# Start the first two output-projection slabs inside the last group's attention tail, with their inputs cut from on-chip tiles

A Trainium2 kernel in raw Bass, reviewed for correctness before it was run.

## The reference

~~~python
import jax, jax.numpy as jnp
from jax import lax
import numpy as np
D_MODEL = 2048
BATCH = 1
SEQ = 512
DEPTH = 1
D_MIX = D_MODEL
HEAD_DIM = 64
RWKV_WIDTH = D_MIX // 2
FOX_WIDTH = D_MIX - RWKV_WIDTH
RWKV_HEADS = RWKV_WIDTH // HEAD_DIM
FOX_HEADS = FOX_WIDTH // HEAD_DIM
DECAY_LORA = max(32, int(round(1.8 * D_MODEL ** 0.5 / 32)) * 32)
ICLR_LORA = max(32, int(round(1.8 * D_MODEL ** 0.5 / 32)) * 32)
GATE_LORA = max(32, int(round(0.6 * D_MODEL ** 0.8 / 32)) * 32)
RWKV_COLS = 3 * RWKV_WIDTH + DECAY_LORA + ICLR_LORA + GATE_LORA
FOX_COLS = 3 * FOX_WIDTH + FOX_HEADS
N_IN = RWKV_COLS + FOX_COLS
D_FF = -(-(8 * D_MODEL) // (3 * 256)) * 256
PLE_DIM = 256
BLOCK_Q = 128
RMS_EPS = 1e-6
GN_EPS = 64e-5
kernel_name = "rwkv7_fox_hybrid_layer"
def rmsnorm(x, g, eps=RMS_EPS):
    xf = x.astype(jnp.float32)
    y = xf * lax.rsqrt(jnp.mean(xf * xf, axis=-1, keepdims=True) + eps)
    return (y * g.astype(jnp.float32)).astype(x.dtype)
def token_shift(u):
    return jnp.pad(u, ((0, 0), (1, 0), (0, 0)))[:, :-1]
def rwkv7_scan(r, w, k, v, kk, a):
    b, s, h, n = r.shape
    seq_first = lambda t: jnp.swapaxes(t, 0, 1)
    def step(state, inp):
        r_t, w_t, k_t, v_t, kk_t, a_t = inp
        sa = jnp.einsum('bhvk,bhk->bhv', state, -kk_t)
        state = (state * w_t[:, :, None, :]
                 + sa[..., None] * (kk_t * a_t)[:, :, None, :]
                 + v_t[..., None] * k_t[:, :, None, :])
        y_t = jnp.einsum('bhvk,bhk->bhv', state, r_t)
        return state, y_t
    state0 = jnp.zeros((b, h, n, n), jnp.float32)
    _, y = lax.scan(step, state0, tuple(seq_first(t) for t in (r, w, k, v, kk, a)))
    return seq_first(y)
def rwkv7_mix(u, mu, w0, w2, a0, a2, g2, k_k, k_a, r_k, lnx_g, lnx_b):
    b, s, _ = u.shape
    u = (u + (token_shift(u) - u) * mu).astype(jnp.float32)
    r, k, v, xw, xa, xg = jnp.split(
        u, np.cumsum([RWKV_WIDTH, RWKV_WIDTH, RWKV_WIDTH, DECAY_LORA, ICLR_LORA]).tolist(), axis=-1)
    w_log = -jax.nn.softplus(-(w0 + jnp.tanh(xw) @ w2)) - 0.5
    decay = jnp.exp(-jnp.exp(w_log))
    a = jax.nn.sigmoid(a0 + xa @ a2)
    g = jax.nn.sigmoid(xg) @ g2
    heads = lambda t: t.reshape(b, s, RWKV_HEADS, HEAD_DIM)
    kk = heads(k * k_k)
    kk = kk / jnp.maximum(jnp.linalg.norm(kk, axis=-1, keepdims=True), 1e-12)
    k = k * (1.0 + (a - 1.0) * k_a)
    rh, kh, vh = heads(r), heads(k), heads(v)
    y = rwkv7_scan(rh, heads(decay), kh, vh, kk, heads(a))
    mean = jnp.mean(y, axis=-1, keepdims=True)
    var = jnp.mean(jnp.square(y - mean), axis=-1, keepdims=True)
    y = ((y - mean) * lax.rsqrt(var + GN_EPS)).reshape(b, s, RWKV_WIDTH) * lnx_g + lnx_b
    bonus = jnp.sum(rh * kh * r_k, axis=-1, keepdims=True) * vh
    y = (y + bonus.reshape(b, s, RWKV_WIDTH)) * g
    return y
def fox_mix(u, q_norm_g, k_norm_g, fgate_b):
    b, s, _ = u.shape
    q, k, v, f_raw = jnp.split(u, [FOX_WIDTH, 2 * FOX_WIDTH, 3 * FOX_WIDTH], axis=-1)
    heads = lambda t: t.reshape(b, s, FOX_HEADS, HEAD_DIM).astype(jnp.float32)
    q = rmsnorm(heads(q), q_norm_g)
    k = rmsnorm(heads(k), k_norm_g)
    v = heads(v)
    log_f = jax.nn.log_sigmoid(f_raw.astype(jnp.float32) + fgate_b)
    c = jnp.cumsum(log_f, axis=1).transpose(0, 2, 1)
    scale = HEAD_DIM ** -0.5
    outs = []
    for blk in range(s // BLOCK_Q):
        s0, s1 = blk * BLOCK_Q, (blk + 1) * BLOCK_Q
        scores = jnp.einsum('bqhd,bkhd->bhqk', q[:, s0:s1], k[:, :s1]) * scale
        bias = c[:, :, s0:s1, None] - c[:, :, None, :s1]
        causal = jnp.arange(s1)[None, :] <= (s0 + jnp.arange(BLOCK_Q))[:, None]
        scores = jnp.where(causal, scores + bias, -jnp.inf)
        probs = jax.nn.softmax(scores, axis=-1)
        outs.append(jnp.einsum('bhqk,bkhd->bqhd', probs, v[:, :s1]))
    return jnp.concatenate(outs, axis=1).reshape(b, s, FOX_WIDTH)
def setup_inputs(seed: int = 0) -> dict:
    key = jax.random.key(seed)
    ks = jax.random.split(key, 32)
    nrm = lambda k, shape, sc: jax.random.normal(k, shape, jnp.float32) * sc
    uni = lambda k, shape, lo, hi: jax.random.uniform(k, shape, jnp.float32, lo, hi)
    L = DEPTH
    return {
        "x": nrm(ks[0], (BATCH, SEQ, D_MODEL), 1.0),
        "p": nrm(ks[1], (DEPTH, BATCH, SEQ, PLE_DIM), 1.0),
        "attn_norm_g": 1.0 + nrm(ks[2], (L, D_MODEL), 0.02),
        "w_in": nrm(ks[3], (L, D_MODEL, N_IN), D_MODEL ** -0.5),
        "shift_mu": uni(ks[4], (L, RWKV_COLS), 0.0, 1.0),
        "w0": uni(ks[5], (L, RWKV_WIDTH), -6.0, 1.0),
        "w2": nrm(ks[6], (L, DECAY_LORA, RWKV_WIDTH), 0.5 * DECAY_LORA ** -0.5),
        "a0": nrm(ks[7], (L, RWKV_WIDTH), 0.1),
        "a2": nrm(ks[8], (L, ICLR_LORA, RWKV_WIDTH), 0.5 * ICLR_LORA ** -0.5),
        "g2": nrm(ks[9], (L, GATE_LORA, RWKV_WIDTH), GATE_LORA ** -0.5),
        "k_k": 0.85 + nrm(ks[10], (L, RWKV_WIDTH), 0.05),
        "k_a": 1.0 + nrm(ks[11], (L, RWKV_WIDTH), 0.05),
        "r_k": nrm(ks[12], (L, RWKV_HEADS, HEAD_DIM), 0.1),
        "lnx_g": 1.0 + nrm(ks[13], (L, RWKV_WIDTH), 0.02),
        "lnx_b": nrm(ks[14], (L, RWKV_WIDTH), 0.02),
        "q_norm_g": 1.0 + nrm(ks[15], (L, HEAD_DIM), 0.02),
        "k_norm_g": 1.0 + nrm(ks[16], (L, HEAD_DIM), 0.02),
        "fgate_b": uni(ks[17], (L, FOX_HEADS), 1.0, 6.0),
        "w_out": nrm(ks[18], (L, D_MIX, D_MODEL), D_MIX ** -0.5),
        "ffn_norm_g": 1.0 + nrm(ks[19], (L, D_MODEL), 0.02),
        "w_gate": nrm(ks[20], (L, D_MODEL, D_FF), D_MODEL ** -0.5),
        "w_up": nrm(ks[21], (L, D_MODEL, D_FF), D_MODEL ** -0.5),
        "w_down": nrm(ks[22], (L, D_FF, D_MODEL), D_FF ** -0.5),
        "ple_proj": nrm(ks[23], (L, PLE_DIM, D_MODEL), PLE_DIM ** -0.5),
        "ple_norm_g": 1.0 + nrm(ks[24], (L, D_MODEL), 0.02),
        "ple_gate_norm_g": 1.0 + nrm(ks[25], (L, D_MODEL), 0.02),
        "ple_gate_w": nrm(ks[26], (L, D_MODEL, D_MODEL), D_MODEL ** -0.5),
        "ple_gate_b": nrm(ks[27], (L, D_MODEL), 0.02),
    }
def reference(x, p, attn_norm_g, w_in, shift_mu, w0, w2, a0, a2, g2, k_k, k_a, r_k,
              lnx_g, lnx_b, q_norm_g, k_norm_g, fgate_b, w_out, ffn_norm_g, w_gate,
              w_up, w_down, ple_proj, ple_norm_g, ple_gate_norm_g, ple_gate_w, ple_gate_b):
    h = x
    for i in range(DEPTH):
        u = rmsnorm(h, attn_norm_g[i]) @ w_in[i]
        u_rwkv, u_fox = u[..., :RWKV_COLS], u[..., RWKV_COLS:]
        y_rwkv = rwkv7_mix(u_rwkv, shift_mu[i], w0[i], w2[i], a0[i], a2[i], g2[i],
                           k_k[i], k_a[i], r_k[i], lnx_g[i], lnx_b[i])
        y_fox = fox_mix(u_fox, q_norm_g[i], k_norm_g[i], fgate_b[i])
        y = jnp.concatenate([y_rwkv, y_fox], axis=-1).astype(h.dtype)
        h = h + y @ w_out[i]
        hn = rmsnorm(h, ffn_norm_g[i])
        h = h + (jax.nn.silu(hn @ w_gate[i]) * (hn @ w_up[i])) @ w_down[i]
        e = rmsnorm(p[i] @ ple_proj[i], ple_norm_g[i])
        gate = jax.nn.sigmoid(rmsnorm(h, ple_gate_norm_g[i]) @ ple_gate_w[i] + ple_gate_b[i])
        h = h + gate * e
    return h
_drawn_inputs = setup_inputs
def setup_inputs(seed=0):
    import zlib
    import numpy as np
    out = dict(_drawn_inputs(seed))
    spreads = {}
    factors = {'attn_norm_g': 3.745,
     'w2': 6.316,
     'a0': 3.718,
     'k_k': 24.826,
     'k_a': 2.961,
     'lnx_g': 46.332,
     'lnx_b': 49.682,
     'q_norm_g': 8.0,
     'k_norm_g': 8.0,
     'ffn_norm_g': 4.532,
     'ple_norm_g': 56.64,
     'ple_gate_norm_g': 64.0,
     'ple_gate_b': 64.0}
    for name, (base, spread) in spreads.items():
        noise = np.random.default_rng([zlib.crc32(name.encode()), seed]).standard_normal(out[name].shape)
        drawn = base * np.exp(spread * noise) if base else spread * noise
        out[name] = __import__('jax').numpy.asarray(drawn.astype(out[name].dtype))
    for name, factor in factors.items():
        out[name] = (out[name] * factor).astype(out[name].dtype)
    return out
~~~

## The kernel before

This version passed the check below.

Parts that the change does not touch are left out, as marked.

~~~python
from contextlib import ExitStack
import math
import concourse.bass as bass
from concourse import mybir
F32 = mybir.dt.float32
F32R = mybir.dt.float32r
BF16 = mybir.dt.bfloat16
U32 = mybir.dt.uint32
ALU = mybir.AluOpType
ACT = mybir.ActivationFunctionType
AX = mybir.AxisListType
P = 128
SEQ = 512
D_MODEL = 2048
KT = D_MODEL // P
HALF = KT // 2
TT = SEQ // P
HD = 64
GROUPS = 4
GH = 4
LORA = 96
LORA_SLABS = 4
GROUP_SLABS = 12
IN_SLABS = LORA_SLABS + GROUPS * GROUP_SLABS
OUT_SLABS = D_MODEL // P
D_FF = 5632
CHUNKS = 4
CF = D_FF // P // CHUNKS
DOWN_HALVES = (6, CF - 6)
N_OUT = IN_SLABS
N_FFN = N_OUT + OUT_SLABS
CHUNK_SLABS = 2 * CF + OUT_SLABS
N_PROJ = N_FFN + CHUNKS * CHUNK_SLABS
PROJ_SLABS = 2
PROJ_TILES = 8
N_GATE = N_PROJ + PROJ_SLABS
TILE_GATE = N_PROJ + PROJ_SLABS * PROJ_TILES
LEVELS = 6
ROUND_AT, SUBTRACT_AT = ((0, 8), (0, 3)), ((0, 8), (2, 4))
ITEMS_START, ITEM_STEPS = 5, 5
PARTS = {"scores": 0, "exp": 1, "scale": 2, "turn": 7, "values": 9}
R0_STAGES, Y0_STAGES, U_STAGE, Y_STAGE, TURN_STAGE = (7, 9), (11, 13), 18, 19, 23
STAGES = 24
NORM_X, NORM_FFN, NORM_GATE, NORM_E = 1, 2, 3, 4
DECAY = math.exp(-0.5)
RMS_EPS, GN_EPS = 1e-6, 64e-5
C_ID, C_ONE, C_BLK, C_STRICT, C_INCL, C_LEVEL, C_COL = [P * i for i in (0, 1, 2, 3, 4, 5, 5 + LEVELS + 1)]
PAR = {}
# ... lines 49 to 51 left out
N_PAR = sum(w for _, w in PAR.values())
MU_K, MU_R, MU_V, K_K, K_A, R_K, W0, A0, LN_G, LN_B = range(10)
NG_PAR = 10
# ... lines 55 to 57 left out
def layer(nc, d):
    sems = {}
    def S(name):
        if name not in sems:
            sems[name] = nc.alloc_semaphore(name)
# ... lines 63 to 72 left out
    f32 = lambda name, shape: nc.dram_tensor(name, shape, F32)
# ... lines 74 to 161 left out
    LM = sb("LM", [P, 2, 2, 2, P])
    RM = sb("RM", [P, 2, 2, 2, P])
# ... lines 164 to 171 left out
    psum = [nc.alloc_psum_tensor(f"bank{i}", [P, SEQ], F32) for i in range(8)]
# ... lines 173 to 181 left out
    CB_RMS, CB_GN, CB_KK, CB_ZERO = range(4)
# ... lines 183 to 286 left out
    def pe_finish(pe, s, kt, gp):
# ... lines 288 to 290 left out
        if s == 0 and kt in (4, 6):
# ... lines 292 to 296 left out
            else:
                pe.wait_ge(S("y_rwkv_ready"), 2 * gp + 1)
            for k in range(2):
                last = nc.tensor.matmul(aux[:], g2_t[:, k, tok(ft)], sig_g[:, k, :], start=k == 0, stop=k == 1)
            last.then_inc(S("g_done"), 1)
    def attention_item(s, kt, part):
        st = KT * s + kt - ITEMS_START - PARTS[part]
        return st // ITEM_STEPS if st % ITEM_STEPS == 0 and 0 <= st < 4 * TT * ITEM_STEPS else None
    def pe_attention(pe, s, kt, gp):
        q = attention_item(s, kt, "scores")
        if q is not None:
# ... lines 308 to 321 left out
            nc.tensor.matmul(bank[:, tok(i)], id16[:, 0:P], id16[:, P:2 * P],
                             start=False, stop=True, skip_group_check=True).then_inc(S("scores_done"), 1)
        q = attention_item(s, kt, "turn")
        if q is not None:
# ... lines 326 to 337 left out
        if q is not None and q % TT == TT - 1:
# ... lines 339 to 343 left out
            if j == 2:
                pe.wait_ge(S("o_ready"), 2 * gp + 1)
            for kb in range(TT):
                last = nc.tensor.matmul(b7[hp(j), kb * P:SEQ], fv_tok[:, kb, j * HD:(j + 1) * HD],
# ... lines 348 to 360 left out
    def pe_recurrence(pe, s, kt, g):
# ... lines 362 to 383 left out
        if k == 3:
            pe.wait_ge(S("R_ready"), 2 * g + 2)
            pe.wait_ge(S("bk_tok_ready"), b + 1)
            grams(b6, R_t, tt, 0).then_inc(S("RM_done"), 1)
        if k == 4:
            if tt == 0 and later:
                pe.wait_ge(S("o_ready"), 2 * g)
            grams(b7, R_t, tt, 1).then_inc(S("RM_done"), 1)
        if k == 5:
            pe.wait_ge(S("TT0_ready"), b + 1)
# ... lines 394 to 473 left out
    def act_rwkv_prep(act, s, kt, g):
# ... lines 475 to 502 left out
        if kind == 2 and kt == 5:
            act.wait_ge(S("bonus_done"), f + 1)
            if not (isinstance(g, int) and g == 0):
                act.wait_ge(S("y_plus_bonus"), 2 * g)
            nc.scalar.activation(bonus[:, ft, :], aux[:], ACT.Copy).then_inc(S("bonus_ready"), 1)
        if s == 3 and kt == 5:
            act_values(act, g, 0)
# ... lines 510 to 517 left out
    def act_fox_prep(act, s, kt, g):
# ... lines 519 to 521 left out
        if 0 <= c < 4 and kt == 2:
            act.wait_ge(tile_evacuated, LORA_SLABS + GROUP_SLABS * g + s)
            nc.scalar.activation(t1[:], u_t[:, 1:SEQ + 1], ACT.Square).then_inc(S("fox_square_ready"), 1)
        if 0 <= c < 4 and kt == 5:
# ... lines 526 to 530 left out
        if c == 4 and kt == 5:
            act_fox_values(act, 2 * g, 0)
    def act_finish(act, s, kt, gp):
        if s == 0 and kt == 2:
            act_fox_values(act, 2 * gp + 1, 1)
    def act_attention(act, s, kt, gp):
        q = attention_item(s, kt, "exp")
        if q is not None:
# ... lines 539 to 555 left out
    def act_recurrence(act, s, kt, g):
# ... lines 557 to 559 left out
        if k == 0:
            act.wait_ge(S("bk_turned"), b + 1)
            if tt > 0:
                act.wait_ge(S("state_step_done"), 3 * g + tt)
            nc.scalar.activation(bk_tok[:], v4(b6), ACT.Copy).then_inc(S("bk_tok_ready"), 1)
        if k == 5:
            act.wait_ge(S("T0_done"), b + 1)
            nc.scalar.activation(T_inv[:], v4(b3), ACT.Copy).then_inc(S("T_ready"), 1)
        if 6 <= k < 6 + 2 * LEVELS and (k - 6) % 2 == 0:
            m = (k - 6) // 2 + 1
            act.wait_ge(S("X_done"), LEVELS * b + m)
            nc.scalar.activation(X_t[:], v4(b4), ACT.Copy).then_inc(S("X_ready"), 1)
        if k == R0_STAGES[1]:
            act.wait_ge(S("R0_done"), b + 1)
            nc.scalar.activation(R0_t[:], b7[:, 0:GH * HD], ACT.Copy).then_inc(S("R0_ready"), 1)
        if k == U_STAGE:
            act.wait_ge(S("U_done"), b + 1)
            nc.scalar.activation(U_t[:], b7[:, GH * HD:2 * GH * HD], ACT.Copy).then_inc(S("U_ready"), 1)
        if k == Y_STAGE:
            act.wait_ge(S("y_stats_ready"), b + 1)
# ... lines 580 to 587 left out
    def evacuate(dve, n, par2):
        dve.wait_ge(weights_used, 2 * n + 2)
        return nc.vector.tensor_tensor(u_t[:, 1:SEQ + 1], psum[par2][:], rstd_x[:], ALU.mult)
    def dve_arrival_rwkv(dve, s, g):
# ... lines 592 to 598 left out
        if s == 1 and not (isinstance(g, int) and g == 0):
            dve.wait_ge(S("fox_v_turned"), 2 * g)
        evacuate(dve, n, (s - 1) % 2).then_inc(tile_evacuated, 1)
        if kind == 1:
            dve.wait_ge(S("K_ready"), f + 1)
        if kind == 2:
            dve.wait_ge(S("bonus_done"), f + 1)
        dve.wait_ge(tile_evacuated, n + 1)
        nc.vector.tensor_tensor(t1[:], u_t[:, 0:SEQ], u_t[:, 1:SEQ + 1], ALU.subtract).then_inc(S("shift_ready"), 1)
        if s == 1:
            dve.wait_ge(S("g_par_landed"), 16 * (g + 1))
# ... lines 610 to 616 left out
        if kind == 1:
            if ft == 0 and not (isinstance(g, int) and g == 0):
                dve.wait_ge(S("y_rwkv_stored"), 32 * g)
            nc.vector.scalar_tensor_tensor(out=R_t[:, ft, :], in0=t1[:], scalar=gp_col(MU_R),
                                           in1=u_t[:, 1:SEQ + 1], op0=ALU.mult, op1=ALU.add
# ... lines 622 to 625 left out
            dve.wait_ge(S("rk_ready"), f + 1)
            nc.vector.tensor_tensor(R_t[:, ft, :], R_t[:, ft, :], d_t[:], ALU.mult).then_inc(S("R_ready"), 1)
        if kind == 2:
            nc.vector.scalar_tensor_tensor(out=t2[:], in0=t1[:], scalar=gp_col(MU_V), in1=u_t[:, 1:SEQ + 1],
# ... lines 630 to 677 left out
    def dve_arrival_fox(dve, s, g):
# ... lines 679 to 683 left out
        if c == 5:
            dve.wait_ge(S("fox_v_turned"), 2 * g + 1)
        evacuate(dve, n, (s - 1) % 2).then_inc(tile_evacuated, 1)
    def dve_fox_prep(dve, s, kt, g):
        c = s - 7
        if 0 <= c < 4 and kt == 6:
# ... lines 690 to 695 left out
            ins.then_inc(S("fox_qk_ready"), 1)
    def dve_finish(dve, s, kt, gp):
        if s == 0 and kt in (4, 6):
            ft = (kt - 4) // 2
            dve.wait_ge(S("g_done"), 2 * gp + ft + 1)
            dve.wait_ge(S("y_plus_bonus"), 2 * gp + ft + 1)
            nc.vector.tensor_tensor(R_t[:, ft, :], R_t[:, ft, :], aux[:], ALU.mult).then_inc(S("y_rwkv_ready"), 1)
    def dve_attention(dve, s, kt, gp):
        q = attention_item(s, kt, "scores")
        if q is not None:
# ... lines 706 to 714 left out
        if q is not None and q % (2 * TT) == 2 * TT - 1:
            j = q // TT
            dve.wait_ge(S("pv_done"), 4 * gp + j + 1)
            if j == 1:
                dve.wait_ge(S("o_stored"), 32 * gp + 1)
            nc.vector.tensor_copy(o_t[:, j // 2, :], b7[:]).then_inc(S("o_ready"), 1)
    def dve_recurrence(dve, s, kt, g):
        tt, k = stage_of(s, kt)
# ... lines 723 to 784 left out
    def pool_rwkv_prep(pool, s, kt, g):
        if s % 3 == 0 and kt == 11:
            pool.wait_ge(S("d_ready"), 2 * g + s // 3 + 1)
            nc.gpsimd.tensor_tensor(sg_t[:], d_t[:], sg_t[:], ALU.subtract).then_inc(S("d_prev_ready"), 1)
    def pool_finish(pool, s, kt, gp):
        if s == 0 and kt in (3, 5):
# ... lines 791 to 815 left out
    def dve_arrival_lora(dve, m):
# ... lines 817 to 820 left out
        if m == 3:
            dve.wait_ge(S("lora_mixed"), 2)
        evacuate(dve, m, m % 2).then_inc(tile_evacuated, 1)
        dve.wait_ge(S("shift_ready"), m + 1)
        if m == 2:
# ... lines 826 to 832 left out
        if m == 0:
# ... lines 834 to 841 left out
            nc.vector.scalar_tensor_tensor(out=cf[fs, 1, :], in0=cf[fs, 0, :], scalar=0.0, in1=cf[fs, 1, :],
                                           op0=ALU.min, op1=ALU.subtract).then_inc(S("forget_step"), 1)
            dve.wait_ge(S("forget_step"), 3)
            for tt in range(TT):
# ... lines 846 to 864 left out
    def pool_arrival_lora(pool, m):
        pool.wait_ge(tile_evacuated, m + 1)
        nc.gpsimd.tensor_tensor(t1[:], u_t[:, 0:SEQ], u_t[:, 1:SEQ + 1], ALU.subtract).then_inc(S("shift_ready"), 1)
    def hn_steps(gain):
        def on_act(act, o, tile, idx, norm):
            act.wait_ge(tile_evacuated, tile + 1)
            nc.scalar.activation(hn_hi[:, o, :], h_t[:, o, :], ACT.Copy, scale=gain_of(gain)[:, o_col(o)]
                                 ).then_inc(S("hn_hi_ready"), 1)
            act.wait_ge(S("h_summed"), idx + norm)
            own_wait(act)
            nc.scalar.activation(sq_s[:], h_t[:, o, :], ACT.Square).then_inc(S("h_squared"), 1)
        def on_dve(dve, o, idx):
            dve.wait_ge(S("hn_hi_ready"), idx + 1)
# ... lines 878 to 882 left out
            nc.gpsimd.tensor_tensor(acc_h[:], acc_h[:], sq_s[:], ALU.add).then_inc(S("h_summed"), 1)
        return on_act, on_dve, on_pool
    def o_col(o):
        return slice(o, o + 1) if isinstance(o, int) else bass.ds(o, 1)
    ffn_norm, gate_norm = hn_steps("ffn_g"), hn_steps("gate_g")
    gate_slab_cols = (HALF * P, HALF * P)
    down_cols = tuple(k * P for k in DOWN_HALVES)
    def pairs(eng, count, body):
        with eng.Fori(0, count - 1) as i:
            body(i, False)
        body(count - 1, True)
    def group_loop(eng, group):
        group(0, None)
        with eng.Fori(0, GROUPS - 1) as i:
            group(i + 1, i)
    slab_of = lambda g, s: LORA_SLABS + GROUP_SLABS * g + s
    ffn_base = lambda c: N_FFN + CHUNK_SLABS * c
    down_base = lambda c: N_FFN + CHUNK_SLABS * c + 2 * CF
    with nc.Block() as block:
        @block.sync
        def _(sp):
            sp.dma_start(par[:], d["params"]).then_inc(S("par_landed"), 16)
            x_quarter = lambda i: d["xT"][4 * i:4 * i + 4].rearrange("k p t -> p k t")
            for i in range(4):
                if i < 2:
                    sp.dma_start(raw[:, i, :], d["w_mix"][0][:, i * HALF * P:(i + 1) * HALF * P]
                                 ).then_inc(raw_landed[i], 16)
                sp.dma_start(x_raw[:, 4 * i:4 * i + 4, :], x_quarter(i)).then_inc(S(f"input_landed_{i}"), 16)
            load_slab(sp, 1, d["w_mix"][1])
            sp.dma_start(ones[:], d["consts"][:, C_ONE:C_ONE + P]).then_inc(S("ones_landed"), 16)
            sp.dma_start(ccol[:], d["consts"][:, C_COL:C_COL + 8]).then_inc(S("ones_landed"), 16)
            sp.dma_start(consts[:], d["consts"]).then_inc(S("consts_landed"), 16)
            sp.dma_start(id16[:], d["id16"]).then_inc(S("consts_landed"), 16)
            def load_params(g):
                sp.dma_start(g_par[:], d["g_params"][g]).then_inc(S("g_par_landed"), 16)
            def load_lora(g):
                for i, w in enumerate(("w2", "a2")):
                    sp.dma_start(w2a2[0:LORA, i, :], d[w][g]).then_inc(S("g_weights_landed"), 16)
            sp.wait_ge(S("in_ready"), KT)
            sp.wait_ge(S("x_summed_pool"), KT // 2)
            sp.wait_ge(S("x_summed_dve"), KT // 2)
            load_params(0)
            load_lora(0)
            for n in range(LORA_SLABS):
                load_slab(sp, n + 2, d["w_mix"][n + 2])
                if n == 1:
                    sp.wait_ge(S("c_ready"), 1)
                    for i in range(2):
                        sp.dma_start(c_dram[i], cf[LORA:LORA + 16, i, :]).then_inc(S("c_stored"), 16)
            def store_rwkv(gp):
                sp.wait_ge(S("y_rwkv_ready"), 2 * gp + 2)
                for ft in range(2):
                    sp.dma_start(y_dram[2 * gp + ft], R_t[:, ft, :]).then_inc(S("y_rwkv_stored"), 16)
            def store_fox(gp):
                sp.wait_ge(S("o_ready"), 2 * gp + 2)
                for pr in range(2):
                    sp.dma_start(y_dram[2 * GROUPS + 2 * gp + pr], o_t[:, pr, :]).then_inc(S("o_stored"), 16)
            def group(g, gp):
                for s in range(GROUP_SLABS):
                    if s == 0 and gp is not None:
# ... lines 943 to 945 left out
                        load_params(g)
                    load_slab(sp, slab_of(g, s) + 2, d["w_mix"][slab_of(g, s) + 2])
                    if gp is not None:
                        if s == 1:
                            store_rwkv(gp)
                        if s == 6:
                            store_fox(gp)
                    if s == 6:
                        sp.dma_start(g2_t[:], d["g2"][g]).then_inc(S("g2_landed"), 16)
                        sp.wait_ge(S("c_stored"), 32)
                        sp.wait_ge(S("aug_ones_ready"), 2)
                        cg = bass.ds(GH * g, GH) if gp is not None else slice(0, GH)
                        sp.dma_start(q_aug[HD + 1:HD + 2, :, :], c_dram[0:1, cg, :]).then_inc(S("c_rows_landed"), 16)
                        sp.dma_start(k_aug[HD:HD + 1, :, :], c_dram[1:2, cg, :]).then_inc(S("c_rows_landed"), 16)
            group_loop(sp, group)
            store_rwkv(GROUPS - 1)
            store_fox(GROUPS - 1)
            sp.wait_ge(S("y_rwkv_stored"), 32 * GROUPS)
            sp.wait_ge(S("o_stored"), 32 * GROUPS + 1)
            for i in range(4):
                sp.dma_start(h_t[:, 4 * i:4 * i + 4, :], y_dram[4 * i:4 * i + 4].rearrange("k p t -> p k t")
                             ).then_inc(S(f"input_landed_{i}"), 16)
            for i in range(4):
                sp.wait_ge(S("in_ready"), KT + 4 * i + 4)
                sp.dma_start(h_t[:, 4 * i:4 * i + 4, :], x_quarter(i)).then_inc(S(f"input_landed_{i}"), 16)
            with sp.Fori(0, OUT_SLABS - 2) as o:
                load_slab(sp, N_OUT + 2 + o, d["w_mix"][N_OUT + 2 + o])
            with sp.Fori(0, 2) as i:
                load_slab(sp, N_FFN + i, d["w_gu"][i])
            sp.wait_ge(weights_used, 2 * N_FFN)
            sp.dma_start(p_raw[:], d["pT"]).then_inc(S("p_landed"), 16)
            with sp.Fori(2, 2 * CF) as i:
                load_slab(sp, N_FFN + i, d["w_gu"][i])
            with sp.Fori(0, OUT_SLABS) as o:
                load_slab(sp, down_base(0) + o, d["w_down"][o], down_cols)
            with sp.Fori(1, CHUNKS) as c:
                with sp.Fori(0, 2 * CF) as i:
                    load_slab(sp, ffn_base(c) + i, d["w_gu"][2 * CF * c + i])
                with sp.Fori(0, OUT_SLABS) as o:
                    load_slab(sp, down_base(c) + o, d["w_down"][OUT_SLABS * c + o], down_cols)
            for u in range(PROJ_SLABS):
# ... lines 987 to 990 left out
        def _(pe):
            for n in range(LORA_SLABS):
                multiply_slab(pe, n, n % 2, in_hi, in_lo,
                              input_ready=(lambda kt: pe.wait_ge(S("in_ready"), kt + 1)) if n == 0 else None)
                if n == 1:
                    pe.wait_ge(S("consts_landed"), 32)
# ... lines 997 to 1001 left out
                                                skip_group_check=True)
                    last.then_inc(S("norm_summed"), 1)
            def group(g, gp):
                for s in range(GROUP_SLABS):
                    def side(kt):
                        if s < 6:
                            if gp is not None:
                                pe_attention(pe, s, kt, gp)
                                pe_finish(pe, s, kt, gp)
                            pe_rwkv_prep(pe, s, kt, g)
                        else:
                            pe_fox_prep(pe, s, kt, g)
                            pe_recurrence(pe, s, kt, g)
                    multiply_slab(pe, slab_of(g, s), s % 2, in_hi, in_lo, side=side)
            group_loop(pe, group)
            for s in range(6):
                for kt in range(KT):
                    pe_attention(pe, s, kt, GROUPS - 1)
                    pe_finish(pe, s, kt, GROUPS - 1)
            out_slab_waits = lambda kt: pe.wait_ge(S("in_ready"), KT + kt + 1)
            for j in range(2):
                multiply_slab(pe, N_OUT + j, j, in_hi, in_lo, input_ready=out_slab_waits if j == 0 else None)
            with pe.Fori(1, OUT_SLABS // 2) as i:
                for j in range(2):
                    multiply_slab(pe, N_OUT + 2 * i + j, j, in_hi, in_lo)
            def gate_up_pair(c, i, first):
                for j in range(2):
                    def side(kt):
                        if first and j == 0:
                            pe.wait_ge(S("hn_ready"), kt + 1)
                        if first and j == 0 and kt == 15:
                            pe.wait_ge(S("h_summed"), KT + 1)
                            nc.tensor.matmul(aux[:], ones[:], acc_h[:], start=True, stop=True,
                                             skip_group_check=True).then_inc(S("norm_summed"), 1)
                    multiply_slab(pe, ffn_base(c) + 2 * i + j, j, hn_hi, hn_lo, side=side)
            def down(c):
                with pe.Fori(0, OUT_SLABS // 2) as i:
# ... lines 1039 to 1054 left out
            for u in range(PROJ_SLABS):
                for r in range(PROJ_TILES):
                    tile = N_PROJ + PROJ_TILES * u + r
                    pe.wait_ge(tile_evacuated, tile - 1)
                    if r % 4 == 0:
                        pe.wait_ge(lo_ready, 2 * (N_PROJ + u) + r // 4 + 1)
                    for k in range(2):
                        last = three_products(psum[tile % 2][:], ring_slots(u % 2, r // 4), ((r % 4) * 2 + k) * P,
                                              p_hi[:, k, :], p_lo[:, k, :], k == 0, k == 1)
                    last.then_inc(weights_used if r % 4 == 3 else S("proj_done"), 1)
                if u == 0:
                    pe.wait_ge(S("h_summed"), 2 * KT + 2)
                    pe.wait_ge(S("norm_ready"), NORM_FFN)
                    nc.tensor.matmul(aux[:], ones[:], acc_h[:], start=True, stop=True).then_inc(S("norm_summed"), 1)
            def gate_slab(o, j, first):
                def side(kt):
                    if first and kt == 15:
                        pe.wait_ge(S("e_summed"), KT)
                        pe.wait_ge(S("norm_ready"), NORM_GATE)
                        nc.tensor.matmul(aux[:], ones[:], acc_e[:], start=True, stop=True,
                                         skip_group_check=True).then_inc(S("norm_summed"), 1)
                after(pe, tile_evacuated, TILE_GATE + o - 1)
                multiply_slab(pe, N_GATE + o, j, hn_hi, hn_lo, side=side)
# ... lines 1078 to 1084 left out
        def _(act):
            act.wait_ge(S("par_landed"), 16)
            nc.scalar.activation(scratch[mybir.EngineType.Activation][:, 0:2], par[:, 0:2], ACT.Copy)
            for kt in range(KT):
                if kt % 4 == 0 and kt < 8:
                    round_slab(act, 0, 0, halves=(kt // 4,))
                act.wait_ge(S(f"input_landed_{kt // 4}"), 16)
                nc.scalar.activation(in_hi[:, kt, :], x_raw[:, kt, :], ACT.Copy, scale=gain_of("attn_g")[:, kt:kt + 1]
                                     ).then_inc(S("in_hi_ready"), 1)
            round_slab(act, 1, 1)
            for kt in range(KT):
# ... lines 1096 to 1112 left out
                for s in range(GROUP_SLABS):
                    if s == 0 and gp is None:
                        act_arrival_lora(act, LORA_SLABS - 1)
                    for kt in range(KT):
                        if kt in ROUND_AT[s < 6]:
                            round_slab(act, slab_of(g, s) + 1, (s + 1) % 2, halves=(ROUND_AT[s < 6].index(kt),))
                        if s < 6:
                            if gp is not None:
                                act_attention(act, s, kt, gp)
                                act_finish(act, s, kt, gp)
                            act_rwkv_prep(act, s, kt, g)
                        else:
                            act_fox_prep(act, s, kt, g)
                            act_recurrence(act, s, kt, g)
            group_loop(act, group)
            for s in range(6):
                for kt in range(KT):
                    act_attention(act, s, kt, GROUPS - 1)
                    act_finish(act, s, kt, GROUPS - 1)
            for kt in range(KT):
                act.wait_ge(S(f"input_landed_{kt // 4}"), 32)
                nc.scalar.activation(in_hi[:, kt, :], h_t[:, kt, :], ACT.Copy).then_inc(S("in_hi_ready"), 1)
            def out_pair(i, last):
                for j in range(2):
                    n = N_OUT + 2 * i + j
                    round_slab(act, n + 1, (j + 1) % 2)
                    ffn_norm[0](act, 2 * i + j, n, 2 * i + j, 1)
            pairs(act, OUT_SLABS // 2, out_pair)
            rstd(rstd_h, NORM_FFN)
            def gate_up_pair(c, i, last):
                for j in range(2):
                    n = ffn_base(c) + 2 * i + j
                    round_slab(act, n + 1, (j + 1) % 2, down_cols if last and j == 1 else gate_slab_cols)
                    t = CF * c + i
                    if j == 0:
                        act.wait_ge(tile_evacuated, n + 1)
                        nc.scalar.activation(silu_s[:], gate_s[:], ACT.Silu).then_inc(S("silu_ready"), 1)
                    else:
                        act.wait_ge(S("act_product_ready"), t + 1)
                        nc.scalar.activation(act_hi[:, i, :], up_s[:], ACT.Copy).then_inc(S("act_hi_ready"), 1)
            def down_pair(c, i, last, final):
                for j in range(2):
# ... lines 1155 to 1160 left out
            for k in range(2):
                nc.scalar.activation(p_hi[:, k, :], p_raw[:, k, :], ACT.Copy).then_inc(S("p_hi_ready"), 1)
            with act.Fori(0, CHUNKS - 1) as c:
                pairs(act, CF, lambda i, last: gate_up_pair(c, i, last))
# ... lines 1165 to 1167 left out
            for u in range(PROJ_SLABS):
                round_slab(act, N_PROJ + u + 1, (u + 1) % 2)
                for r in range(PROJ_TILES):
                    t = PROJ_TILES * u + r
                    act.wait_ge(tile_evacuated, N_PROJ + t + 1)
                    after(act, S("e_summed"), t - 1)
                    nc.scalar.activation(sq_e[:, t % 2, :], e_t[:, t, :], ACT.Square).then_inc(S("e_squared"), 1)
                if u == 0:
                    rstd(rstd_h, NORM_GATE)
            def gate_slot(o, j, last):
                if not last:
                    round_slab(act, N_GATE + o + 1, (j + 1) % 2)
                if isinstance(o, int) and o == 0:
                    rstd(rstd_e, NORM_E)
                act.wait_ge(tile_evacuated, TILE_GATE + o + 1)
                nc.scalar.activation(silu_s[:], gate_s[:], ACT.Sigmoid, bias=gain_of("gate_b")[:, o_col(o)]
                                     ).then_inc(S("gate_ready"), 1)
# ... lines 1185 to 1192 left out
        def _(dve):
            dve.wait_ge(S("par_landed"), 16)
            for kt in range(KT):
                if kt % 4 == 0 and kt < 8:
                    subtract_slab(dve, 0, 0, halves=(kt // 4,))
                dve.wait_ge(S("in_hi_ready"), kt + 1)
                nc.vector.scalar_tensor_tensor(out=in_lo[:, kt, :], in0=x_raw[:, kt, :],
                                               scalar=gain_of("attn_g")[:, kt:kt + 1],
                                               in1=in_hi[:, kt, :].bitcast(F32), op0=ALU.mult, op1=ALU.subtract
                                               ).then_inc(S("in_ready"), 1)
            subtract_slab(dve, 1, 1)
            nc.vector.memset(scratch[mybir.EngineType.DVE][:, 0:1], 0.0).then_inc(S("o_stored"), 1)
            nc.vector.memset(acc_x[:, 0, :], 0.0).then_inc(S("acc_cleared"), 1)
            dve.wait_ge(S("acc_cleared"), 1)
# ... lines 1207 to 1230 left out
                        dve_arrival_fox(dve, s, g)
                    for kt in range(KT):
                        if kt in SUBTRACT_AT[s < 6]:
                            subtract_slab(dve, slab_of(g, s) + 1, (s + 1) % 2,
                                          halves=(SUBTRACT_AT[s < 6].index(kt),))
                        if s < 6:
                            if gp is not None:
                                dve_attention(dve, s, kt, gp)
                                dve_finish(dve, s, kt, gp)
                            dve_rwkv_prep(dve, s, kt, g)
                        else:
                            dve_fox_prep(dve, s, kt, g)
                            dve_recurrence(dve, s, kt, g)
            group_loop(dve, group)
            dve_arrival_fox(dve, GROUP_SLABS, GROUPS - 1)
            for s in range(6):
                for kt in range(KT):
                    dve_attention(dve, s, kt, GROUPS - 1)
                    dve_finish(dve, s, kt, GROUPS - 1)
            for kt in range(KT):
                dve.wait_ge(S("in_hi_ready"), KT + kt + 1)
                nc.vector.tensor_tensor(in_lo[:, kt, :], h_t[:, kt, :], in_hi[:, kt, :].bitcast(F32), ALU.subtract
                                        ).then_inc(S("in_ready"), 1)
            def add_to_residual(o, n, j):
                dve.wait_ge(weights_used, 2 * n + 2)
                nc.vector.tensor_tensor(h_t[:, o, :], h_t[:, o, :], psum[j][:], ALU.add).then_inc(tile_evacuated, 1)
            for i in range(4):
                dve.wait_ge(S(f"input_landed_{i}"), 48)
            def out_pair(i, last):
                for j in range(2):
                    o, n = 2 * i + j, N_OUT + 2 * i + j
                    subtract_slab(dve, n + 1, (j + 1) % 2)
                    add_to_residual(o, n, j)
                    ffn_norm[1](dve, o, o)
            pairs(dve, OUT_SLABS // 2, out_pair)
            dve.wait_ge(S("norm_ready"), NORM_FFN)
            def gate_up_pair(c, i, last):
                for j in range(2):
                    n = ffn_base(c) + 2 * i + j
                    subtract_slab(dve, n + 1, (j + 1) % 2, down_cols if last and j == 1 else gate_slab_cols)
                    t = CF * c + i
                    dve.wait_ge(weights_used, 2 * n + 2)
                    if j == 0:
                        nc.vector.tensor_tensor(gate_s[:], psum[0][:], rstd_h[:], ALU.mult
                                                ).then_inc(tile_evacuated, 1)
                    else:
                        dve.wait_ge(S("low_part_ready"), 2 + t)
                        nc.vector.tensor_tensor(up_s[:], psum[1][:], rstd_h[:], ALU.mult
                                                ).then_inc(tile_evacuated, 1)
                        dve.wait_ge(tile_evacuated, n + 1)
                        dve.wait_ge(S("silu_ready"), t + 1)
                        nc.vector.tensor_tensor(up_s[:], up_s[:], silu_s[:], ALU.mult
# ... lines 1283 to 1302 left out
            for u in range(PROJ_SLABS):
                subtract_slab(dve, N_PROJ + u + 1, (u + 1) % 2)
                for r in range(PROJ_TILES):
                    t = PROJ_TILES * u + r
                    if r % 4 == 3:
                        dve.wait_ge(weights_used, 2 * (N_PROJ + u) + r // 4 + 1)
                    else:
                        dve.wait_ge(S("proj_done"), 3 * (t // 4) + t % 4 + 1)
                    nc.vector.tensor_copy(e_t[:, t, :], psum[(N_PROJ + t) % 2][:]).then_inc(tile_evacuated, 1)
            def gate_slot(o, j, last):
                n = N_GATE + o
# ... lines 1314 to 1320 left out
                nc.vector.scalar_tensor_tensor(out=up_s[:], in0=e_t[:, o, :], scalar=gain_of("ple_g")[:, o_col(o)],
                                               in1=rstd_e[:], op0=ALU.mult, op1=ALU.mult).then_inc(S("e_ready"), 1)
                dve.wait_ge(weights_used, 2 * n + 2)
                nc.vector.tensor_tensor(gate_s[:], psum[j][:], rstd_h[:], ALU.mult
                                        ).then_inc(tile_evacuated, 1)
                dve.wait_ge(S("gate_ready"), o + 1)
                dve.wait_ge(S("e_ready"), o + 1)
                nc.vector.tensor_tensor(up_s[:], up_s[:], silu_s[:], ALU.mult).then_inc(S("gated"), 1)
                dve.wait_ge(S("gated"), o + 1)
                nc.vector.tensor_tensor(h_t[:, o, :], h_t[:, o, :], up_s[:], ALU.add).then_inc(S("out_ready"), 1)
            gate_slot(0, 0, False)
            gate_slot(1, 1, False)
# ... lines 1333 to 1338 left out
        def _(pool):
# ... lines 1340 to 1342 left out
            for i in range(KT // 2):
                pool.wait_ge(S("x_squared_odd"), i + 1)
                after(pool, S("x_summed_pool"), i)
                nc.gpsimd.tensor_tensor(acc_x[:, 1, :], acc_x[:, 1, :], sqx[:, 2 * (i % 2) + 1, :], ALU.add
                                        ).then_inc(S("x_summed_pool"), 1)
            pool.wait_ge(S("in_ready"), KT)
            pool.wait_ge(S("x_summed_dve"), KT // 2)
            pool.wait_ge(S("x_summed_pool"), KT // 2)
# ... lines 1351 to 1362 left out
                        if gp is None:
                            pool_arrival_lora(pool, LORA_SLABS - 1)
                    for kt in range(KT):
                        if s < 6:
                            if gp is not None:
                                pool_attention(pool, s, kt, gp)
                                pool_finish(pool, s, kt, gp)
                            pool_rwkv_prep(pool, s, kt, g)
                        else:
                            pool_recurrence(pool, s, kt, g)
            group_loop(pool, group)
            for s in range(6):
                for kt in range(KT):
                    pool_attention(pool, s, kt, GROUPS - 1)
                    pool_finish(pool, s, kt, GROUPS - 1)
            pool.wait_ge(S("y_rwkv_stored"), 32 * GROUPS)
            pool.wait_ge(S("o_stored"), 32 * GROUPS + 1)
            nc.gpsimd.memset(acc_h[:], 0.0).then_inc(S("h_summed"), 1)
            def sum_squares(first):
                with pool.Fori(0, KT) as o:
                    ffn_norm[2](pool, first + o)
            sum_squares(0)
            pool.wait_ge(S("norm_summed"), NORM_FFN)
            nc.gpsimd.memset(acc_h[:], 0.0).then_inc(S("h_summed"), 1)
            sum_squares(KT)
            pool.wait_ge(weights_used, 2 * N_PROJ)
            nc.gpsimd.memset(acc_e[:], 0.0).then_inc(S("sums_cleared"), 1)
            pool.wait_ge(S("sums_cleared"), 2)
            for o in range(KT):
                pool.wait_ge(S("e_squared"), o + 1)
                after(pool, S("e_summed"), o)
                nc.gpsimd.tensor_tensor(acc_e[:], acc_e[:], sq_e[:, o % 2, :], ALU.add).then_inc(S("e_summed"), 1)
            with pool.Fori(0, OUT_SLABS) as o:
                pool.wait_ge(S("out_ready"), o + 1)
                pool.dma_start(d["out"][o], h_t[:, o, :]).then_inc(S("out_stored"), 16)
            pool.wait_ge(S("out_stored"), 16 * OUT_SLABS)
def tiles(w):
    k, n = w.shape
# ... lines 1401 to 1403 left out
def kernel(x, p, attn_norm_g, w_in, shift_mu, w0, w2, a0, a2, g2, k_k, k_a, r_k, lnx_g, lnx_b, q_norm_g,
# ... lines 1405 to 1409 left out
    A = lambda v: np.asarray(v)[0]
    wi, mu = A(w_in), A(shift_mu)
    RW = 1024
# ... lines 1413 to 1465 left out
    d = {k: nc.dram_tensor(k, v.shape, mybir.dt.from_np(v.dtype), kind="ExternalInput").ap()
         for k, v in arrays.items()}
    d["out"] = nc.dram_tensor("out", [KT, P, SEQ], F32, kind="ExternalOutput").ap()
# ... lines 1469 to 1472 left out
~~~

## The change

After the last group, the attention tail used to run alone; then the last group's y was stored, and all of y was reloaded, split into high and low parts and multiplied. The change loads the twelve y tiles of earlier groups straight into `in_lo`, takes the last four from `R_t` and `o_t`, and splits them on a fixed step schedule (`cut_at`) while attention still runs. The tensor engine multiplies each tile into banks 0 and 1 for the first two output slabs five steps later. Weight rounding moves one slab further ahead, and the residual input x is loaded into `h_t` once the last split is done.

~~~diff
--- before.py
+++ after.py
@@ -894,8 +894,20 @@
     def group_loop(eng, group):
         group(0, None)
         with eng.Fori(0, GROUPS - 1) as i:
             group(i + 1, i)
+    TAIL_TILES = [*range(6), *range(8, 14), 6, 7, 14, 15]
+    cut_step = lambda i: 12 + 3 * i + 6 * (i == KT - 2) if i < KT - 1 else KT * 6
+    cut_at = {cut_step(i): i for i in range(KT)}
+    multiplied_at = {cut_step(i) + 5: i for i in range(KT - 1)}
+    fox_tiles = KT - 2
+    def tail_source(kt):
+        if kt in (6, 7):
+            return R_t[:, kt - 6, :]
+        return o_t[:, kt - fox_tiles, :] if kt >= fox_tiles else in_lo[:, kt, :].bitcast(F32)
+    def tail_steps(each):
+        for st in range(6 * KT + 1):
+            each(st, st // KT, st % KT)
     slab_of = lambda g, s: LORA_SLABS + GROUP_SLABS * g + s
     ffn_base = lambda c: N_FFN + CHUNK_SLABS * c
     down_base = lambda c: N_FFN + CHUNK_SLABS * c + 2 * CF
     with nc.Block() as block:
@@ -917,15 +929,17 @@
                 sp.dma_start(g_par[:], d["g_params"][g]).then_inc(S("g_par_landed"), 16)
             def load_lora(g):
                 for i, w in enumerate(("w2", "a2")):
                     sp.dma_start(w2a2[0:LORA, i, :], d[w][g]).then_inc(S("g_weights_landed"), 16)
+            load_slab(sp, 2, d["w_mix"][2])
             sp.wait_ge(S("in_ready"), KT)
             sp.wait_ge(S("x_summed_pool"), KT // 2)
             sp.wait_ge(S("x_summed_dve"), KT // 2)
             load_params(0)
             load_lora(0)
             for n in range(LORA_SLABS):
-                load_slab(sp, n + 2, d["w_mix"][n + 2])
+                if n > 0:
+                    load_slab(sp, n + 2, d["w_mix"][n + 2])
                 if n == 1:
                     sp.wait_ge(S("c_ready"), 1)
                     for i in range(2):
                         sp.dma_start(c_dram[i], cf[LORA:LORA + 16, i, :]).then_inc(S("c_stored"), 16)
@@ -957,19 +971,20 @@
                         cg = bass.ds(GH * g, GH) if gp is not None else slice(0, GH)
                         sp.dma_start(q_aug[HD + 1:HD + 2, :, :], c_dram[0:1, cg, :]).then_inc(S("c_rows_landed"), 16)
                         sp.dma_start(k_aug[HD:HD + 1, :, :], c_dram[1:2, cg, :]).then_inc(S("c_rows_landed"), 16)
             group_loop(sp, group)
-            store_rwkv(GROUPS - 1)
-            store_fox(GROUPS - 1)
-            sp.wait_ge(S("y_rwkv_stored"), 32 * GROUPS)
-            sp.wait_ge(S("o_stored"), 32 * GROUPS + 1)
+            sp.wait_ge(weights_used, 2 * N_OUT)
+            sp.wait_ge(S("y_rwkv_stored"), 32 * (GROUPS - 1))
+            sp.wait_ge(S("o_stored"), 32 * (GROUPS - 1) + 1)
             for i in range(4):
-                sp.dma_start(h_t[:, 4 * i:4 * i + 4, :], y_dram[4 * i:4 * i + 4].rearrange("k p t -> p k t")
-                             ).then_inc(S(f"input_landed_{i}"), 16)
+                kt = TAIL_TILES[3 * i]
+                sp.dma_start(in_lo[:, kt:kt + 3, :].bitcast(F32), y_dram[kt:kt + 3].rearrange("k p t -> p k t")
+                             ).then_inc(S(f"y_landed_{i}"), 16)
+            load_slab(sp, N_OUT + 2, d["w_mix"][N_OUT + 2])
+            sp.wait_ge(S("in_ready"), 2 * KT)
             for i in range(4):
-                sp.wait_ge(S("in_ready"), KT + 4 * i + 4)
                 sp.dma_start(h_t[:, 4 * i:4 * i + 4, :], x_quarter(i)).then_inc(S(f"input_landed_{i}"), 16)
-            with sp.Fori(0, OUT_SLABS - 2) as o:
+            with sp.Fori(1, OUT_SLABS - 2) as o:
                 load_slab(sp, N_OUT + 2 + o, d["w_mix"][N_OUT + 2 + o])
             with sp.Fori(0, 2) as i:
                 load_slab(sp, N_FFN + i, d["w_gu"][i])
             sp.wait_ge(weights_used, 2 * N_FFN)
@@ -1013,15 +1028,31 @@
                             pe_fox_prep(pe, s, kt, g)
                             pe_recurrence(pe, s, kt, g)
                     multiply_slab(pe, slab_of(g, s), s % 2, in_hi, in_lo, side=side)
             group_loop(pe, group)
-            for s in range(6):
-                for kt in range(KT):
-                    pe_attention(pe, s, kt, GROUPS - 1)
-                    pe_finish(pe, s, kt, GROUPS - 1)
-            out_slab_waits = lambda kt: pe.wait_ge(S("in_ready"), KT + kt + 1)
+            def tail(st, s, kt):
+                pe_attention(pe, s, kt, GROUPS - 1)
+                pe_finish(pe, s, kt, GROUPS - 1)
+                if st in multiplied_at:
+                    i = multiplied_at[st]
+                    if i == 0:
+                        pe.wait_ge(tile_evacuated, N_OUT)
+                        pe.wait_ge(lo_ready, 2 * N_OUT + 4)
+                    pe.wait_ge(S("in_ready"), KT + i + 1)
+                    k = TAIL_TILES[i]
+                    for j in range(2):
+                        three_products(psum[j][:], ring_slots(j, k // HALF), k % HALF * P, in_hi[:, k, :],
+                                       in_lo[:, k, :], i == 0, False)
+            tail_steps(tail)
+            pe.wait_ge(S("in_ready"), 2 * KT)
             for j in range(2):
-                multiply_slab(pe, N_OUT + j, j, in_hi, in_lo, input_ready=out_slab_waits if j == 0 else None)
+                s, k = ring_slots(j, 1), KT - 1
+                w_h, w_l = (w[:, s, k % HALF * P:(k % HALF + 1) * P] for w in (w_hi, w_lo))
+                nc.tensor.matmul(psum[j][:], w_h, in_hi[:, k, :], start=False, stop=False, skip_group_check=True)
+                nc.tensor.matmul(psum[j][:], w_h, in_lo[:, k, :], start=False, stop=False, skip_group_check=True
+                                 ).then_inc(weights_used, 1)
+                nc.tensor.matmul(psum[j][:], w_l, in_hi[:, k, :], start=False, stop=True, skip_group_check=True
+                                 ).then_inc(weights_used, 1)
             with pe.Fori(1, OUT_SLABS // 2) as i:
                 for j in range(2):
                     multiply_slab(pe, N_OUT + 2 * i + j, j, in_hi, in_lo)
             def gate_up_pair(c, i, first):
@@ -1124,19 +1155,31 @@
                         else:
                             act_fox_prep(act, s, kt, g)
                             act_recurrence(act, s, kt, g)
             group_loop(act, group)
-            for s in range(6):
-                for kt in range(KT):
-                    act_attention(act, s, kt, GROUPS - 1)
-                    act_finish(act, s, kt, GROUPS - 1)
-            for kt in range(KT):
-                act.wait_ge(S(f"input_landed_{kt // 4}"), 32)
-                nc.scalar.activation(in_hi[:, kt, :], h_t[:, kt, :], ACT.Copy).then_inc(S("in_hi_ready"), 1)
+            def tail(st, s, kt):
+                act_attention(act, s, kt, GROUPS - 1)
+                act_finish(act, s, kt, GROUPS - 1)
+                if st in (1, 3):
+                    round_slab(act, N_OUT + 1, 1, halves=(st // 2,))
+                if st in cut_at:
+                    i = cut_at[st]
+                    k = TAIL_TILES[i]
+                    if i < 12:
+                        act.wait_ge(S(f"y_landed_{i // 3}"), 16)
+                    elif k < HALF:
+                        act.wait_ge(S("y_rwkv_ready"), 2 * GROUPS)
+                    else:
+                        act.wait_ge(S("o_ready"), 2 * (GROUPS - 1) + k - fox_tiles + 1)
+                    if i == 0:
+                        act.wait_ge(weights_used, 2 * N_OUT)
+                    nc.scalar.activation(in_hi[:, k, :], tail_source(k), ACT.Copy).then_inc(S("in_hi_ready"), 1)
+            tail_steps(tail)
             def out_pair(i, last):
                 for j in range(2):
                     n = N_OUT + 2 * i + j
-                    round_slab(act, n + 1, (j + 1) % 2)
+                    if not (last and j == 1):
+                        round_slab(act, n + 2, j)
                     ffn_norm[0](act, 2 * i + j, n, 2 * i + j, 1)
             pairs(act, OUT_SLABS // 2, out_pair)
             rstd(rstd_h, NORM_FFN)
             def gate_up_pair(c, i, last):
@@ -1242,25 +1285,30 @@
                             dve_fox_prep(dve, s, kt, g)
                             dve_recurrence(dve, s, kt, g)
             group_loop(dve, group)
             dve_arrival_fox(dve, GROUP_SLABS, GROUPS - 1)
-            for s in range(6):
-                for kt in range(KT):
-                    dve_attention(dve, s, kt, GROUPS - 1)
-                    dve_finish(dve, s, kt, GROUPS - 1)
-            for kt in range(KT):
-                dve.wait_ge(S("in_hi_ready"), KT + kt + 1)
-                nc.vector.tensor_tensor(in_lo[:, kt, :], h_t[:, kt, :], in_hi[:, kt, :].bitcast(F32), ALU.subtract
-                                        ).then_inc(S("in_ready"), 1)
+            def tail(st, s, kt):
+                dve_attention(dve, s, kt, GROUPS - 1)
+                dve_finish(dve, s, kt, GROUPS - 1)
+                if st in (2, 4):
+                    subtract_slab(dve, N_OUT + 1, 1, halves=(st // 2 - 1,))
+                if st in cut_at:
+                    i = cut_at[st]
+                    k = TAIL_TILES[i]
+                    dve.wait_ge(S("in_hi_ready"), KT + i + 1)
+                    nc.vector.tensor_tensor(in_lo[:, k, :], tail_source(k), in_hi[:, k, :].bitcast(F32), ALU.subtract
+                                            ).then_inc(S("in_ready"), 1)
+            tail_steps(tail)
             def add_to_residual(o, n, j):
                 dve.wait_ge(weights_used, 2 * n + 2)
                 nc.vector.tensor_tensor(h_t[:, o, :], h_t[:, o, :], psum[j][:], ALU.add).then_inc(tile_evacuated, 1)
-            for i in range(4):
-                dve.wait_ge(S(f"input_landed_{i}"), 48)
             def out_pair(i, last):
                 for j in range(2):
                     o, n = 2 * i + j, N_OUT + 2 * i + j
-                    subtract_slab(dve, n + 1, (j + 1) % 2)
+                    if not (last and j == 1):
+                        subtract_slab(dve, n + 2, j)
+                    if isinstance(o, int) and o == 0:
+                        dve.wait_ge(S("input_landed_0"), 32)
                     add_to_residual(o, n, j)
                     ffn_norm[1](dve, o, o)
             pairs(dve, OUT_SLABS // 2, out_pair)
             dve.wait_ge(S("norm_ready"), NORM_FFN)
@@ -1374,10 +1422,9 @@
             for s in range(6):
                 for kt in range(KT):
                     pool_attention(pool, s, kt, GROUPS - 1)
                     pool_finish(pool, s, kt, GROUPS - 1)
-            pool.wait_ge(S("y_rwkv_stored"), 32 * GROUPS)
-            pool.wait_ge(S("o_stored"), 32 * GROUPS + 1)
+            pool.wait_ge(S("in_ready"), 2 * KT)
             nc.gpsimd.memset(acc_h[:], 0.0).then_inc(S("h_summed"), 1)
             def sum_squares(first):
                 with pool.Fori(0, KT) as o:
                     ffn_norm[2](pool, first + o)
~~~

## The check

The check is the build for the chip, then a run in the instruction-level simulator with its race detector on. The run must end, and the outputs must be finite and agree with the reference within bounds. The ways it can end:

A. it passes
B. a data race: two accesses to the same memory (SBUF, PSUM or DRAM) that nothing orders, a PSUM bank conflict among them
C. a semaphore race: a wait that different increments can meet, or an increment or clear that is not ordered with a wait and can change what the wait sees
D. deadlock or hang: instructions wait on each other for ever, whether the build finds the cycle, the simulator stops, or the run times out
E. NaN or inf turns up in an output or on the way
F. wrong values: finite, but they differ from the reference by more than the check allows
G. a read of memory that was never written or still holds another tile's data, or an access out of bounds
H. the build refuses the kernel: no space, an operand or instruction that the hardware rules do not allow, or a check of the builder such as low-precision accumulation
I. the chip stops the program with an error

## The review, before the run

**Tail schedule.** `cut_step` gives 12, 15, …, 51 for i = 0..13, then 60 for i = 14 and 96 for i = 15. `tail_steps` runs st = 0..96. At st = 96 every `attention_item` is at least 82, beyond the limit of 80, so no extra item appears. Products come at cut + 5, and i = 15 is done after the tail.

**Sources.** `TAIL_TILES` takes y tiles 0–5 and 8–13 from DRAM, which are groups 0–2. SP waits for `y_rwkv_stored` 96 and `o_stored` 97 (six stores of 16 each, plus one from the memset). Tiles 6 and 7 wait for `y_rwkv_ready` 8, tile 14 for `o_ready` 7, and tile 15 for `o_ready` 8. All these counts match.

**in_lo and in_hi.** The y load waits for `weights_used` 2 * N_OUT, so the last input slab has been read. ACT waits for the same value at i = 0. DVE overwrites `in_lo` in place only after `in_hi_ready`, which follows ACT's read. PE waits for `in_ready` KT + i + 1. Safe.

**Banks 0 and 1.** PE waits for `tile_evacuated` N_OUT before the `start` at i = 0. N_OUT = 52 is even, so j matches the slab parity. Attention already ran beside these banks in the group loop. Safe.

**Weights.** Slab N_OUT is prepared in group 3 at s = 11, and slab N_OUT + 1 at tail steps 1–4. `lo_ready` 2 * N_OUT + 4 matches. The last products raise `weights_used` from 104 to 106 and then 108; the second increment for each slab is on its last matmul. The look-ahead of n + 2 skips only N_FFN + 1, which `gate_up_pair` prepares. The load of slab N_OUT + 2 moves ahead and its Fori starts at 1, so 13 loads remain in it. The early load of slab 2 is skipped at n == 0, so it is not issued twice.

**Deadlock.** Each cross-engine wait in the tail points to an earlier or equal step. DVE copies `o_t` at about steps 49 and 89, before the cuts at 60 and 96. No cycle found.

**h_t (least trust).** SP writes x with `sp.dma_start(h_t[:, 4 * i:4 * i + 4, :], x_quarter(i))`, raising `input_landed_i` from 16 to 32. DVE reads and writes the same bytes in `add_to_residual`. The old code held DVE with four waits for 48. The new code has one wait, guarded by `if isinstance(o, int) and o == 0`.

`out_pair` is called through `pairs`, whose body runs under `with eng.Fori(0, count - 1) as i`. There `i` is a runtime loop value, so `o = 2 * i + j` is not a Python int. The kernel relies on this elsewhere: `group_loop` passes `i + 1`, and `isinstance(g, int) and g == 0` picks out the unrolled first call. The only int call of `out_pair` is i = 7, with o = 14 and 15. The guard is therefore never true, and no `input_landed` wait is emitted on DVE.

No other edge covers the add for o = 0. `add_to_residual(0, N_OUT, 0)` waits for `weights_used` 106, which PE reaches three matmuls after `in_ready` 32. SP issues the x loads on that same `in_ready` 32, and each is 1 MiB. The slab that DVE subtracts just before, N_OUT + 2, was queued before x, so even an assumed queue order gives nothing for o = 0. For o ≥ 1 only later weight loads on the queue could suggest an order. The Trainium skill's page "DMA: Bandwidth & Descriptors" says completion is not FIFO per issuing engine. Quarters 1–3 have no `input_landed` wait in any case.

The DMA write and the vector engine's read-modify-write of `h_t` are unordered, so the race detector should report it. Without a report, on a chip the residual could lose x or be overwritten.

**Numerics.** The split into three products is unchanged; only the order of accumulation differs.

A 3%, B 88%, C 1%, D 2%, E 1%, F 2%, G 1%, H 2%, I 0%.

Forecast: B

## The result

The version failed with a data race.

~~~text
RaceCondition: Single-core race (core 0)
READ(h_t_73) without proper synchronization with prior op WRITE(h_t_73) that updates input_landed_0 to 32, but this READ only waited on input_landed_0 >= 16. The prior op is SDMA packets on HWDGE queue of SP (qSPDynamicHW) engines 0,1,2,3,4,5,6,7,8,9,10,11,12,13,14,15 (#161 on engine 0).
Prior Instruction I-526 :  SP DMACopy wait:S[in_ready]>=32 out=[dt.float32@h_t_73_set:[[8192, 128], [512, 4], [1, 512]]] in=[dt.float32@xT_set:[[512, 128], [65536, 4], [1, 512]]] queue=qSPDynamicHW mode=Copy oob_is_err=True cce_op=AluOpType.bypass single_packet=False ant_dge_precooked=True  update:S[input_landed_0]+=16
Current Instruction I-8651 : DVE TensorTensor out=[dt.float32@h_t_73_set:R[DVE_tmp_8656][[8192, 128], [1, 512]]] in=[dt.float32@h_t_73_set:R[DVE_tmp_8656][[8192, 128], [1, 512]], dt.float32@bank0_set:[[512, 128], [1, 512]]] op=AluOpType.add  update:S[tile_evacuated]++1
~~~

## The repair

A later version passed the same check. Against the failing version:

~~~diff
--- before.py
+++ after.py
@@ -1300,23 +1300,27 @@
             tail_steps(tail)
             def add_to_residual(o, n, j):
                 dve.wait_ge(weights_used, 2 * n + 2)
                 nc.vector.tensor_tensor(h_t[:, o, :], h_t[:, o, :], psum[j][:], ALU.add).then_inc(tile_evacuated, 1)
             def out_pair(i, last):
                 for j in range(2):
                     o, n = 2 * i + j, N_OUT + 2 * i + j
                     if not (last and j == 1):
                         subtract_slab(dve, n + 2, j)
-                    if isinstance(o, int) and o == 0:
-                        dve.wait_ge(S("input_landed_0"), 32)
                     add_to_residual(o, n, j)
                     ffn_norm[1](dve, o, o)
-            pairs(dve, OUT_SLABS // 2, out_pair)
+            dve.wait_ge(S("input_landed_0"), 32)
+            out_pair(0, False)
+            for i in range(1, 4):
+                dve.wait_ge(S(f"input_landed_{i}"), 32)
+            with dve.Fori(1, OUT_SLABS // 2 - 1) as i:
+                out_pair(i, False)
+            out_pair(OUT_SLABS // 2 - 1, True)
             dve.wait_ge(S("norm_ready"), NORM_FFN)
             def gate_up_pair(c, i, last):
                 for j in range(2):
                     n = ffn_base(c) + 2 * i + j
                     subtract_slab(dve, n + 1, (j + 1) % 2, down_cols if last and j == 1 else gate_slab_cols)
                     t = CF * c + i
                     dve.wait_ge(weights_used, 2 * n + 2)
                     if j == 0:
                         nc.vector.tensor_tensor(gate_s[:], psum[0][:], rstd_h[:], ALU.mult
~~~

## Why

**The fault.** DVE lost its order against the DMA that reloads x into `h_t`. In the tail SP waits for `in_ready` 2 * KT = 32 and then issues four loads, `sp.dma_start(h_t[:, 4 * i:4 * i + 4, :], x_quarter(i))`. Each raises its own `input_landed_i` from 16 to 32.

DVE then updates the same bytes in `nc.vector.tensor_tensor(h_t[:, o, :], h_t[:, o, :], psum[j][:], ALU.add)`. The earlier version held DVE with `dve.wait_ge(S(f"input_landed_{i}"), 48)` for all four quarters. The change deleted those waits and put one wait under `if isinstance(o, int) and o == 0`.

**Why the guard is dead.** `pairs(dve, OUT_SLABS // 2, out_pair)` traces the body twice. The first call sits in `with eng.Fori(0, count - 1) as i:`, so `i` and `o = 2 * i + j` are runtime values and `isinstance(o, int)` is false. The second call is `body(7, True)`, with o = 14 and 15. Neither call satisfies the guard, so no wait is emitted.

**How this becomes the message.** The prior write waits for `in_ready` >= 32 and adds 16 to `input_landed_0`. Its output pattern has 4 tiles of 512 elements per partition, one x quarter. The current instruction is a DVE add whose `h_t` address comes from the register `DVE_tmp_8656`, as expected of the body inside the Fori.

The tool credits DVE with only `input_landed_0` >= 16, the value left by the first x load into `x_raw`. The code suggests that DVE gained this through ACT's opening wait and `in_hi_ready`; the tool does not say so.

No other edge helps. The add for o = 0 waits for `weights_used` 106. PE reaches that three matmuls after its own wait for `in_ready` 32, the same event that releases the DMA.

**The repair.** It drops the guard and peels the first trip. `dve.wait_ge(S("input_landed_0"), 32)` stands before `out_pair(0, False)`, which covers o = 0 and 1, both in quarter 0. The loop `for i in range(1, 4)` then waits for the other three quarters at 32 before `with dve.Fori(1, OUT_SLABS // 2 - 1) as i`, which covers o = 2 to 13. `out_pair(OUT_SLABS // 2 - 1, True)` covers 14 and 15.

The trips are still 0, 1 to 6, and 7, so the increment counts do not change. The threshold is 32 rather than 48 because y now lands on `y_landed_i`.

This is a cure. Every add now follows full completion of the DMA that wrote its tile. ACT's reads of `h_t` wait for `tile_evacuated`, which the add raises, so they are ordered too.

Peeling serves overlap: the first pair needs only quarter 0. Placing all four waits before the unchanged `pairs` call should remove the race as well (not run). The repair also moves the wait ahead of `subtract_slab(dve, n + 2, j)` for the first slab; the race does not depend on that.

**What the evidence does not settle.** The one report shown concerns quarter 0 only. Quarters 1 to 3 had no `input_landed` wait either, by reading the code, but no report shows them. The values the failing version would have produced are not shown.

## On a chip

It would very probably do harm: the vector add could read `h_t` before x arrives, or have its sum overwritten by the late DMA, which gives a wrong residual with no error. This rests on the code, which has no wait between the two, and on the Trainium skill's page "DMA: Bandwidth & Descriptors", by which data is only known to have landed once the full completion increment has arrived. No chip run is shown.

## The review in hindsight

The forecast was right, in letter, buffer and mechanism. The deciding step was to ask what type `o` has at each traced call: "The guard is therefore never true, and no `input_landed` wait is emitted on DVE." It followed from reading `pairs`, which unrolls the last trip, against `group_loop`, which unrolls the first. The same `isinstance` test works under one and is dead under the other.

The second useful step was to look for a substitute edge and close it with numbers: `weights_used` 106 comes three matmuls after `in_ready` 32, which also releases the DMA. The register-addressed add in the tool's message agrees with the reading.

The places the review called safe, such as the tail schedule, the source waits, the banks and the weight look-ahead, stand unchanged in the version that passed.

## What to carry to other kernels

When a wait is placed under a test such as `isinstance(o, int) and o == 0`, list every call the builder traces and the type of the index in each; a helper that unrolls only the last trip never gives the integer 0 here. When a change removes waits on a DMA's semaphore, check every quarter or slot that the old waits covered, not only the first. Neither a shared trigger nor, by itself, a place in the same queue orders a consumer after a DMA. Look for a wait on its full completion count, made by the consumer or by an engine whose later signal the consumer waits for, and check that no other DMA in flight can meet that count in its place; the Trainium skill's page "DMA: Bandwidth & Descriptors" explains why queue order alone and partial counts do not serve.
